# A change to a kernel

A Trainium2 kernel in raw Bass. Each change is traced through the code before it is run; then its result is given, and at the end why.

## The inputs

From the reference program:

~~~python
D_MODEL = 2048
BATCH = 1
SEQ = 256
DEPTH = 2
N_MIXERS = 4
EPS = 1e-6
SSM_D_INNER = 2 * D_MODEL
SSM_HEAD_DIM = 64
SSM_N_HEADS = SSM_D_INNER // SSM_HEAD_DIM
SSM_N_GROUPS = 8
SSM_HEADS_PER_GROUP = SSM_N_HEADS // SSM_N_GROUPS
SSM_D_STATE = 128
SSM_CONV = 4
SSM_CHUNK = 128
SSM_CONV_DIM = SSM_D_INNER + 2 * SSM_N_GROUPS * SSM_D_STATE
SSM_IN_DIM = SSM_D_INNER + SSM_CONV_DIM + SSM_N_HEADS
NSA_N_HEADS = 16
NSA_HEAD_DIM = D_MODEL // NSA_N_HEADS
NSA_KV_GROUPS = 4
NSA_HEADS_PER_GROUP = NSA_N_HEADS // NSA_KV_GROUPS
NSA_KV_DIM = NSA_KV_GROUPS * NSA_HEAD_DIM
NSA_CMP_STRIDE = 16
NSA_CMP_BLOCK = 2 * NSA_CMP_STRIDE
NSA_CMP_HIDDEN = 256
NSA_SEL_BLOCK = 64
NSA_TOP_N = 16
NSA_WINDOW = 512
NSA_Q_BLOCK = 32
NSA_IN_DIM = NSA_N_HEADS * NSA_HEAD_DIM + 6 * NSA_KV_DIM + 3 * NSA_N_HEADS
NSA_FORCE = 1e4
GDN_QK_HEADS = 16
GDN_V_HEADS = 32
GDN_HEAD_DIM = 128
GDN_KEY_DIM = GDN_QK_HEADS * GDN_HEAD_DIM
GDN_VAL_DIM = GDN_V_HEADS * GDN_HEAD_DIM
GDN_CONV = 4
~~~

The reference program's inputs, by name, type and shape:

~~~text
x: float32 [1, 256, 2048]
mix_norm: float32 [2, 2048]
ffn_norm: float32 [2, 2048]
ssm_w_in: float32 [1, 2048, 10304]
ssm_conv_w: float32 [1, 4, 6144]
ssm_conv_b: float32 [1, 6144]
ssm_dt_bias: float32 [1, 64]
ssm_a_log: float32 [1, 64]
ssm_d: float32 [1, 64]
ssm_norm: float32 [1, 4096]
ssm_w_out: float32 [1, 4096, 2048]
nsa_w_in: float32 [1, 2048, 5168]
nsa_q_norm: float32 [1, 128]
nsa_k_norm: float32 [1, 128]
nsa_cmp_pos: float32 [1, 32, 128]
nsa_cmp_k_w1: float32 [1, 4096, 256]
nsa_cmp_k_w2: float32 [1, 256, 128]
nsa_cmp_v_w1: float32 [1, 4096, 256]
nsa_cmp_v_w2: float32 [1, 256, 128]
nsa_w_out: float32 [1, 2048, 2048]
gdn_w_in: float32 [0, 2048, 12352]
gdn_conv_w: float32 [0, 4, 8192]
gdn_a_log: float32 [0, 32]
gdn_dt_bias: float32 [0, 32]
gdn_norm: float32 [0, 128]
gdn_w_out: float32 [0, 4096, 2048]
sgu_w_in: float32 [0, 2048, 8192]
sgu_norm: float32 [0, 4096]
sgu_w_s: float32 [0, 16, 128, 128]
sgu_b_s: float32 [0, 16, 128]
sgu_w_out: float32 [0, 4096, 2048]
ffn_w_gu: float32 [2, 2048, 11264]
ffn_conv_w: float32 [2, 3, 5632]
ffn_conv_b: float32 [2, 5632]
ffn_w_down: float32 [2, 5632, 2048]
~~~

## The kernel

This version passes the check below. Parts that the changes do not touch are left out, as marked.

~~~python
from contextlib import ExitStack
import numpy as np
import concourse.bass as bass
from concourse import mybir
P = 128
T = 256
L = 128
D_TILES = 2048 // P
RING = 4
UNIT = 8
WARM = 12
EPS = 1e-6
GROUPS = 8
GH = 8
HD = 64
XT_G = 4
HEADS = GROUPS * GH
S_TILES = XT_G * GROUPS
FFN_TILES = 5632 // P
KVG = 4
HPG = 4
NCMP = T // 16 - 1
CMP_L = 32
CMP_N = 2 * KVG * NCMP
KVS_ORDER = [0, 1, 2, 3, 8, 9, 10, 11, 4, 5, 6, 7, 12, 13, 14, 15]
CMP_GAPS = [3, 4, 5, 5, 6, 7, 8, 8, 9, 10, 11, 11, 12, 13, 14, 14]
SET_TILES = (0, 8, 4, 12)
# ... lines 28 to 33 stand in the diff
F32 = mybir.dt.float32
F32R = mybir.dt.float32r
ACT = mybir.ActivationFunctionType
# ... lines 37 to 42 left out
CONST = {}
_at = 0
for _name, _n in (("mix_norm", 2 * D_TILES), ("ffn_norm", 2 * D_TILES), ("ssm_conv_w", 6 * GROUPS * 4),
# ... lines 46 to 48 left out
    CONST[_name] = _at
    _at += _n
N_CONST = _at
class Phase:
    def __init__(self, before, blocks, tiles, dram, first_tile=0, per_body=2, banks=None, together=1, first_banks=None):
        self.unit0 = before.unit0 + before.units if before else -PLAIN_UNITS
        self.tile0 = before.tile0 + before.tiles if before else 0
# ... lines 56 to 61 left out
        self.banks = banks or [(self.tile0 + k + 1) % 2 for k in range(per_body)]
# ... lines 63 to 97 left out
def trunk(nc, x_in, consts_in, head_in, w_ssm_in, w_ssm_out, w_gu0, w_gu1, w_down0, w_down1, w_nsa_in,
          w_cmp, w_cmp2, w_nsa_out, out):
    ph = {}
    last = None
    for name, blocks, tiles, dram, *more in (
# ... lines 103 to 109 stand in the diff
            last = ph[name] = Woven(last, blocks, tiles, dram, [9 + m for m in KVS_ORDER], CMP_GAPS, w_cmp)
        else:
            last = ph[name] = Phase(last, blocks, tiles, dram, *more)
    order = list(ph)
    unit_sizes = [n for name in order for n in ph[name].sizes * ph[name].n][PLAIN_UNITS:]
    ctx = ExitStack()
    with ctx:
        def sb(name, shape, dt=F32, on=None):
            return (on or ctx).enter_context(nc.sbuf_tensor(name, shape, dt))
        def sem(name):
            return ctx.enter_context(nc.semaphore(name))
# ... lines 121 to 123 left out
        resid = sb("resid", [P, D_TILES, T])
        xn = sb("xn", [P, D_TILES, 2 * T], F32R)
        cst = sb("cst", [P, N_CONST])
        ones = sb("ones", [P, P])
        ident = sb("ident", [P, P])
# ... lines 129 to 133 left out
        def col(name, i=0):
            a = CONST[name] + i
            return cst[:, a:a + 1]
        with ExitStack() as st:
            with ExitStack() as st2:
                xsq = sb("xsq", [P, D_TILES, T], F32, st2)
# ... lines 140 to 142 left out
                wdt = sb("wdt", [P, D_TILES, HEADS], F32, st2)
# ... lines 144 to 167 left out
        with ExitStack() as st:
            with ExitStack() as st2:
                cin = [sb(f"cin{i}", [P, CMP_L * CMP_N], F32R, st2) for i in range(2)]
            o_nsa = sb("o_nsa", [P, D_TILES, 2 * T], F32R, st)
            kv = sb("kv", [P, 24, T], F32, st)
            q = sb("q", [P, D_TILES, T], F32, st)
# ... lines 174 to 176 left out
            gate = sb("gate", [P, T], F32, st)
            gate_t = sb("gate_t", [P, 2, 48], F32, st)
# ... lines 179 to 183 left out
            rst = sb("rst", [P, 4], F32, st)
            pr2 = sb("pr2", [P, 2, 2, 3 * L], F32, st)
            prc = sb("prc", [P, 3, 2, ROWS], F32, st)
# ... lines 187 to 192 left out
            cin_f = [q[:, 8 * i:8 * i + 8].rearrange("p a t -> p (a t)")[:, 0:CMP_L * KVG * NCMP].rearrange(
                "p (l g n) -> p l g n", l=CMP_L, g=KVG) for i in range(2)]
            kt = [kv[:, a:a + 4].rearrange("p a t -> p (a t)") for a in (12, 20)]
# ... lines 196 to 201 stand in the diff
            krc = sb("krc", [P, KVG * NCMP], F32, st)
            q_st, qsq = q[:, 0:HPG], q[:, HPG:2 * HPG]
            prs = [pr2[:, 0], pr2[:, 1], q[:, 13:16].rearrange("p a t -> p (a t)").rearrange("p (b n) -> p b n", b=2)]
            pts = [kv[:, 8:12].rearrange("p (b a) t -> p b (a t)", b=2), q[:, 9:13].rearrange("p (b a) t -> p b (a t)", b=2)]
            v_st = kv[:, 6:8].rearrange("p a t -> p (a t)")
        pick = ident[:].rearrange("p (h r) -> p h r", r=ROWS)[:, :, 0]
        def q_std_t(G):
            return ps[1 if is_body(G, KVG - 1) else 2][:, 480:480 + 2 * HPG]
        ps = [ctx.enter_context(nc.psum_tensor(f"ps{i}", [P, 2 * T], F32)) for i in range(4)]
# ... lines 211 to 226 left out
        tile_out = sem("tile_out")
# ... lines 228 to 248 left out
        cum_landed, ecum_ready, cum_masked, cex_ready = sem("cum_landed"), sem("ecum_ready"), sem("cum_masked"), sem("cex_ready")
        decay_ready, w_ready = sem("decay_ready"), sem("w_ready")
        xd_ready, y_done, yz_step, ysq_ready = sem("xd_ready"), sem("y_done"), sem("yz_step"), sem("ysq_ready")
# ... lines 252 to 257 stand in the diff
        chid_ready, cmp_copied, cmp_folded = sem("chid_ready"), sem("cmp_copied"), sem("cmp_folded")
        fold_zero, fold_half, fold_set = sem("fold_zero"), sem("fold_half"), sem("fold_set")
        kcmp_done, vcmp_done, kcmp_out, vcmp_out = sem("kcmp_done"), sem("vcmp_done"), sem("kcmp_out"), sem("vcmp_out")
# ... lines 261 to 264 left out
        gexp_ready, gsig_step, gt_done, gt_ready = sem("gexp_ready"), sem("gsig_step"), sem("gt_done"), sem("gt_ready")
        qsq_ready, qss_done, qstd_ready, rq_step = sem("qsq_ready"), sem("qss_done"), sem("qstd_ready"), sem("rq_step")
        qstd_turned = sem("qstd_turned")
        floor_set, mask_zero, mask_ready = sem("floor_set"), sem("mask_zero"), sem("mask_ready")
# ... lines 269 to 272 left out
        def loop(eng, first, n, body):
# ... lines 274 to 277 left out
            elif n - first > 2:
                with eng.Fori(first + 1, n) as i:
                    body(i)
        def bodies(eng, p, body):
            loop(eng, 0, p.n - 1, lambda i: body(i, (p.sizes * 3)[RING:]))
# ... lines 283 to 289 stand in the diff
        def crosses(p):
            return p.tile0 - PLAIN_TILES - (ph["kvs"].tiles if p.tile0 > ph["kvs"].tile0 else 0)
        def norm_weight(n, m):
            at = CONST["ffn_norm" if n % 2 else "mix_norm"] + n // 2 * D_TILES
            return cst[:, bass.ds(m + at, 1)]
# ... lines 295 to 305 left out
        def _(sp):
            def load(p):
                def body(i):
                    for v in range(p.body):
# ... lines 310 to 315 left out
                        if p is ph["kvs"]:
# ... lines 317 to 324 left out
            for c, (m0, m1) in enumerate(X_PIECES):
                sp.dma_start(resid[:, m0:m1], x_in[:, m0:m1]).then_inc(x_landed[c], 16)
# ... lines 327 to 331 left out
            p = ph["down1"]
            def store(m):
                sp.wait_ge(tile_out, p.tile0 + 1 + m)
                sp.dma_start(out[:, m], resid[:, m]).then_inc(out_stored, 16)
            loop(sp, 0, D_TILES, store)
            sp.wait_ge(out_stored, 16 * D_TILES)
        @block.scalar
        def _(act):
            act.dma_start(cst[:, 0:D_TILES], consts_in[:, 0:D_TILES]).then_inc(gains_landed, 16)
            act.wait_ge(eps_set, 1)
            act.activation(rstd[:, 0:2], eps[:], ACT.Sqrt)
            def round_unit(c, n, i=0, step=0):
# ... lines 344 to 349 left out
                act.activation(w_hi[:, slot, 0:n * P], raw[:, slot, 0:n * P], ACT.Copy).then_inc(unit_rounded, 1)
# ... lines 351 to 423 left out
            def scan_decay(g, half):
                act.wait_ge(cum_masked, g + 1)
                for h in DECAY_HEADS[half]:
                    for c in range(2):
                        last = act.activation(wcum[:, h, c], wcum[:, h, c], ACT.Exp, bias=tk[:, 2 + c, bass.ds(g * GH + h, 1)])
# ... lines 429 to 474 left out
            def weighted(n, m, p):
                act.wait_ge(tile_out, p.tile0 + 1 + m)
                act.activation(xn[:, bass.ds(m, 1), 0:T], resid[:, bass.ds(m, 1)], ACT.Copy, scale=norm_weight(n, m)).then_inc(xn_rounded, 1)
            def out_tiles(p, n):
                def body(i, nxt):
                    for v in range(p.body):
# ... lines 481 to 486 left out
                        if v in p.ends(i) and p is not ph["down1"]:
# ... lines 488 to 491 left out
                if n < 4:
                    weighted(n, D_TILES - 1, p)
            def ffn(l, p_gu, p_down):
                def body(j, nxt):
                    jj = j + l * FFN_TILES
                    gate_at = 2 if is_body(j, 0) else 1
                    for v in range(4):
# ... lines 499 to 503 left out
                        if v == gate_at + 1:
                            act.wait_ge(tile_out, p_gu.tile0 + 1 + 2 * j)
                            act.wait_ge(gate_act, jj)
                            act.activation(gcv[:], gpad[:, 2:2 + T], ACT.Identity,
                                           scale=cst[:, bass.ds(j * 3 + (CONST["ffn_conv_w"] + 3 * l * FFN_TILES + 2), 1)],
                                           bias=cst[:, bass.ds(j + (CONST["ffn_conv_b"] + l * FFN_TILES), 1)]).then_inc(gconv_begun, 1)
# ... lines 510 to 513 left out
                        if v == 3:
                            take_cross(p_gu, j, 1)
                            act.wait_ge(h_formed, jj + 1)
                            act.activation(hid[:, bass.ds(j, 1), 0:T], up[:].rearrange("p (o t) -> p o t", o=1), ACT.Copy).then_inc(hid_rounded, 1)
# ... lines 518 to 520 left out
            ffn(0, ph["gu0"], ph["down0"])
            def plain_tiles(p, body_extra=None):
                def body(i, nxt):
                    for v in range(p.body):
                        round_unit(p.unit0 + RING + v, nxt[v], i, p.body)
                        if v == 2 and p is ph["kvc"] and is_body(i, 0):
                            stream_std(2)
                        if v in p.ends(i):
                            take_cross(p, i, p.ends(i)[v])
# ... lines 530 to 538 stand in the diff
                               cin_f[i].rearrange("p l g n -> p l (g n)"), ACT.Copy).then_inc(cin_rounded, 1)
            def key_squares(n):
                act.wait_ge(cin_ready, 1)
                act.wait_ge(ksq_ready, n)
                act.wait_ge(tile_out, ph["kvs"].tile0 + 4 * n + 4)
                for a in range(2 * KVG):
                    last = act.activation(kt_sq[:, a * P:(a + 1) * P], kt[n][:, a * P:(a + 1) * P], ACT.Square, accum_out=krs[:, 2 * KVG * n + a:2 * KVG * n + a + 1])
                last.then_inc(ksq_ready, 1)
            def key_std():
                act.wait_ge(ksq_ready, 2)
                act.activation(krs[:], krs[:], ACT.Sqrt, scale=1.0 / P, bias=eps[:, 0:1]).then_inc(kstd_ready, 1)
            def keys_out():
                act.wait_ge(kqn_ready, 1)
                for n in range(2):
                    for t in range(2):
                        act.wait_ge(k_turned, 2 * n + t + 1)
                        act.activation(keys[n][:, :, t * L:(t + 1) * L], ps[TURN_BANKS[2 * n + t]][:].rearrange("p (g k) -> p g k", g=KVG),
                                       ACT.Copy, scale=kqn[:]).then_inc(k_ready, 1)
            def cmp_copy(i):
                act.wait_ge(unit_used, p.unit0 + p.inner_at[8 * i + 7] + 1)
                act.wait_ge(cin_ready, 2)
                act.activation(halves[i], ps[7][0:CMP_N, 0:T], ACT.Copy).then_inc(cmp_copied, 1)
# ... lines 561 to 564 left out
            p = ph["kvs"]
# ... lines 566 to 575 left out
            def exps(G, h):
                u = slot_of(G, h)
                act.wait_ge(nm_ready, G * HPG + (h + 1))
                for b in range(3):
                    for c in range(2):
                        rows = prc[:, u, c, 0:NCMP] if b == 0 else prs[u][:, b - 1, 0:L] if c == 0 else prs[u][:, b - 1, L:3 * L]
                        last = act.activation(rows, rows, ACT.Exp, scale=rq[:, c, h:h + 1],
                                              bias=nm[:, h, 2 * b + c:2 * b + c + 1], accum_out=den[:, h, 2 * b + c:2 * b + c + 1])
                last.then_inc(exp_done, 1)
            def pt0_copy(G, h):
                act.wait_ge(turned_p, G * HPG + (h + 1))
                act.activation(pts[h % 2][:, 0, 0:3 * L], ps[6][:, 0:3 * L], ACT.Copy)
                act.activation(pts[h % 2][0:ROWS + NCMP, 0, 3 * L:4 * L], ps[6][0:ROWS + NCMP, 3 * L:4 * L], ACT.Copy).then_inc(pt0_ready, 1)
            def o_round(G, h):
                act.wait_ge(o_done, G * HPG + (h + 1))
                act.activation(o_nsa[:, bass.ds(G * HPG + h, 1), 0:T].rearrange("p o (c l) -> p (o c) l", c=2), out_banks(G, h),
                               ACT.Copy).then_inc(o_rounded, 1)
# ... lines 593 to 611 left out
            def q_body(g):
                p = ph["q"]
                for v in range(p.body):
# ... lines 615 to 617 left out
                    if not is_body(g, 0):
                        if not is_body(g, 1):
                            before(g - 2, v)
# ... lines 621 to 626 stand in the diff
                    elif v == 4:
# ... lines 628 to 633 stand in the diff
                o_round(G - 1, 2)
                query_roots(G)
                exps(G, 0)
# ... lines 637 to 655 left out
            out_tiles(ph["nsa_out"], 3)
            ffn(1, ph["gu1"], ph["down1"])
        @block.tensor
        def _(pe):
            def gemm_unit(p, i, v, x, n=T):
                k, cut = p.plan(i)[v]
                k0, slot = sum(p.cuts[:cut]), (p.unit0 + v) % RING
                t = p.tile0 + k
                acc = bank(p, i, k)
                before = p.bank_age
                if p is ph["q"] and is_body(i, 0) and k < 2:
                    pe.wait_ge(tile_out, ph["kvs"].tile0 + 8)
                elif p.first_banks and is_body(i, 1):
                    pe.wait_ge(tile_out, p.tile0)
                elif cut == 0 and not (p.first_banks and is_body(i, 0)) and (not isinstance(i, int) or t + i * p.per_body >= before):
                    pe.wait_ge(tile_out, t - before + 1 + i * p.per_body)
                pe.wait_ge(unit_split, p.unit0 + v + 1 + i * p.body)
                blocks(acc, x, range(k0, k0 + p.sizes[v]), slot, p.blocks, n)
            def blocks(acc, x, kbs, slot, n_blocks, n=T, quarters=False, b0=0, last=True):
                for b, kb in enumerate(kbs, b0):
                    cols = slice(b * P, (b + 1) * P)
                    if quarters and kb % 4 == 0:
                        pe.wait_ge(xn_ready, kb // 4 + 1)
                    pe.matmul(acc[:, n:2 * n], w_lo[:, slot, cols], x[:, kb, 0:n], start=(kb == 0), stop=False, skip_group_check=True)
                    mm = pe.matmul(acc[:, 0:2 * n], w_hi[:, slot, cols], x[:, kb, 0:2 * n], start=False, stop=(kb == n_blocks - 1),
                                   skip_group_check=True)
                if last:
                    mm.then_inc(unit_used, 1)
            def cmp_unit(p, v, u):
                i, slot = u // 8, (p.unit0 + v) % RING
                if u % 8 == 0:
                    pe.wait_ge(cin_ready, i + 1)
# ... lines 688 to 690 left out
                for b in range(4):
# ... lines 692 to 695 left out
                    mm = pe.matmul(acc, rows, lo, start=False, stop=(l == CMP_L - 1))
                mm.then_inc(unit_used, 1)
            def cmp_fold(i):
# ... lines 699 to 701 left out
                for f in range(2):
                    mm = pe.matmul(ps[FOLD_BANK][:, f * KVG * NCMP:(f + 1) * KVG * NCMP], halves[i][:, f * P:(f + 1) * P],
# ... lines 704 to 721 left out
            def gemm(p, x, first=0, n=T):
                def body(i):
                    for v in range(p.body):
                        gemm_unit(p, i, v, x, n)
                loop(pe, first, p.n, body)
# ... lines 727 to 731 left out
            for c, (m0, m1) in enumerate(X_PIECES):
                pe.wait_ge(xsq_ready, c + 1)
                for m in range(m0, m1):
                    mm = pe.matmul(ps[2][m % 4 * ROWS:(m % 4 + 1) * ROWS, 0:T], ones[:, 0:ROWS], xsq[:, m], start=(m < 4), stop=(m >= D_TILES - 4))
# ... lines 736 to 746 left out
            for kb in range(1, D_TILES):
                mm = plain_block(kb)
            mm.then_inc(tile0_done, 1)
            pe.wait_ge(wdt_landed, 16)
            for kb in range(D_TILES):
                mm = pe.matmul(ps[4][kb % 2 * HEADS:(kb % 2 + 1) * HEADS, 0:T], wdt[:, kb], xg[kb // 4][:, kb % 4],
# ... lines 753 to 760 left out
            def turn_dt():
                pe.wait_ge(ncum_ready, 1)
                pe.wait_ge(wend_ready, 1)
                for a, src in enumerate((wcum[0:HEADS, 4, 0], wcum[0:HEADS, 4, 1], wcum[0:HEADS, 6, 0], wcum[0:HEADS, 6, 1],
                                         wcum[0:HEADS, 7, 0])):
                    mm = pe.transpose(ps[3][:, a * HEADS:(a + 1) * HEADS], src, ident[0:HEADS, 0:HEADS])
# ... lines 767 to 779 left out
            def scan_y(g):
# ... lines 781 to 783 left out
                for h in range(GH):
# ... lines 785 to 788 left out
                    mm = pe.matmul(y[:, L:T], xw[:, xh], cex[:, h], start=False, stop=True)
                mm.then_inc(y_done, 1)
# ... lines 791 to 795 left out
            def ssm_body(g, scan=True):
                for v in range(0 if scan else 4, p.body):
                    gemm_unit(p, g, v, xn)
# ... lines 799 to 802 left out
                    elif v == 15:
# ... lines 804 to 819 left out
            gemm(p, y_ssm, first=1)
            def ffn(l, p_gu, p_down):
                gemm_first(1 + 2 * l, p_gu)
                for j in (1, 2):
                    for v in range(p_gu.body):
                        gemm_unit(p_gu, j, v, xn)
                spacer(3, ssq[:])
                gemm(p_gu, xn, first=3)
# ... lines 828 to 830 left out
                        pe.wait_ge(hid_ready, l * FFN_TILES + sum(p_down.cuts[:c + 1]))
                    gemm_unit(p_down, 0, v, hid)
                gemm(p_down, hid, first=1)
# ... lines 834 to 840 stand in the diff
                if u == 0 and n < 3:
                    pe.wait_ge(tile_out, p.tile0 + (-1, 0, 4)[n])
                elif u == 0:
                    pe.wait_ge(k_ready, 2)
                pe.wait_ge(unit_split, p.unit0 + v + 1)
                for b in range(2):
                    kb = 2 * u + b
                    hi, lo = (w[:, slot].rearrange("p (m k n) -> p m k n", m=4, k=2)[:, :, b] for w in (w_hi, w_lo))
                    for t, acc in enumerate(accs):
                        x_hi, x_lo = (xn[:, kb, a + t * L:a + (t + 1) * L] for a in (0, T))
                        pe.matmul(acc, x_hi, lo, start=(kb == 0), stop=False, skip_group_check=True)
                        pe.matmul(acc, x_hi, hi, start=False, stop=False, skip_group_check=True)
                        mm = pe.matmul(acc, x_lo, hi, start=False, stop=(kb == D_TILES - 1), skip_group_check=True)
                mm.then_inc(unit_used, 1)
            def turn_keys():
                pe.wait_ge(kt_ready, 1)
                for n in range(2):
                    for t in range(2):
                        for g in range(KVG):
                            mm = pe.transpose(ps[TURN_BANKS[2 * n + t]][:, g * L:(g + 1) * L], kt[n][:, (t * KVG + g) * P:(t * KVG + g + 1) * P],
                                              ident[:])
                        mm.then_inc(k_turned, 1)
            p = ph["kvs"]
            steps = {9: lambda: cmp_fold(0), 10: turn_keys}
            for v in range(p.body):
                if p.order[v][0] is None:
                    cmp_unit(p, v, p.order[v][1])
                else:
# ... lines 869 to 874 stand in the diff
                pe.wait_ge(chid_ready, 2)
                for m in range(2):
                    mm = pe.matmul(ps[6][:, 0:KVG * NCMP], w2[:, m], chid[:, m], start=(m == 0), stop=(m == 1))
                mm.then_inc(kcmp_done, 1)
                for g in range(KVG):
                    for m in range(2):
                        mm = pe.matmul(ps[7][0:NCMP, g * P:(g + 1) * P], chid[:, 2 + m, g * NCMP:(g + 1) * NCMP], w2[:, 2 + m],
# ... lines 882 to 891 stand in the diff
                pe.wait_ge(qsq_ready, HPG * (G + 1))
                if not is_body(G, 0):
                    pe.wait_ge(pt0_ready, HPG * G - 1)
                for h in range(HPG):
                    mm = pe.matmul(ps[6][h * ROWS:(h + 1) * ROWS, 0:T], ones[:, 0:ROWS], qsq[:, h], start=True, stop=True)
                mm.then_inc(qss_done, 1)
            def turn_query_roots(G):
# ... lines 899 to 901 left out
                for c in range(2):
                    mm = pe.matmul(q_std_t(G)[:, c * HPG:(c + 1) * HPG], psq[:, c * L:(c + 1) * L], pick, start=True, stop=True)
                mm.then_inc(qstd_turned, 1)
            def scores(G, h):
# ... lines 906 to 908 left out
                pe.wait_ge(tile_out, ph["q"].tile0 + (h + 1) + G * HPG)
# ... lines 910 to 913 left out
                mm = pe.matmul(ps[3][:, L:3 * L], q_st[:, h, L:T], kvf[:, bass.ds((G + 16) * T, T)], start=True, stop=True)
                mm.then_inc(scores_done, 1)
            def turn_probs(G, h):
# ... lines 917 to 920 left out
                for b in range(2):
                    for a in range(3):
                        mm = pe.transpose(ps[6 + b][:, a * L:(a + 1) * L], prs[u][:, b, a * L:(a + 1) * L], ident[:])
                    if b == 0:
                        pe.transpose(ps[6][0:ROWS + NCMP, 3 * L:4 * L], prc[:, u].rearrange("p c n -> p (c n)")[:, 0:ROWS + NCMP], ident[:])
                mm.then_inc(turned_p, 1)
            def outputs(G, h):
# ... lines 928 to 931 left out
                if not isinstance(G, int) or 1 <= G * HPG + h < D_TILES - 1:
# ... lines 933 to 936 left out
                for c in range(2):
                    at = slice(c * ROWS, c * ROWS + NCMP)
                    mm = pe.matmul(o[:, c], vcs[at], pth[at, 0, 3 * L:4 * L], start=False, stop=True)
                mm.then_inc(o_done, 1)
# ... lines 941 to 1025 left out
        def _(dve):
            TT, TS, STT = dve.tensor_tensor, dve.tensor_scalar, dve.scalar_tensor_tensor
# ... lines 1028 to 1144 left out
            def scan_yz(g):
                dve.wait_ge(y_done, g + 1)
                dve.wait_ge(xd_ready, g + 1)
                for b in range(2):
                    pair = yz[:, 2 * b:2 * b + 2].rearrange("p a t -> p (a t)")
                    last = TT(pair, ps[2 + b][:], pair, ALU.add)
# ... lines 1151 to 1154 left out
            def scan_norm(g):
# ... lines 1156 to 1158 left out
                for t in range(XT_G):
                    last = STT(yz[:, t], yz[:, t], cst[:, bass.ds(g * XT_G + (CONST["ssm_norm"] + t), 1)], grs[:], ALU.mult, ALU.mult)
# ... lines 1161 to 1212 left out
            def out_tiles(p, n):
                def body(i, nxt):
                    for v in range(p.body):
# ... lines 1216 to 1225 left out
                        if v in p.ends(i):
# ... lines 1227 to 1230 left out
                            if p is ph["down1"]:
                                dve.wait_ge(unit_used, p.unit0 + v + 1 + i * p.body)
                                TT(row, row, bank(p, i, k)[:, T:2 * T], ALU.add).then_inc(resid_step, 1)
                                dve.wait_ge(resid_step, RESID[p.tile0] + k + 1 + i * p.per_body)
                                TT(row, bank(p, i, k)[:, 0:T], row, ALU.add).then_inc(tile_out, 1)
                                continue
                            dve.wait_ge(cross_copied, crosses(p) + k + 1 + i * p.per_body)
                            TT(row, row, cross[:, t], ALU.add).then_inc(resid_step, 1)
                            dve.wait_ge(resid_step, RESID[p.tile0] + k + 1 + i * p.per_body)
                            TT(row, bank(p, i, k)[:, 0:T], row, ALU.add).then_inc(tile_out, 1)
                bodies(dve, p, body)
                if n < 4:
                    weighted_rest(n, D_TILES - 1)
            RESID = {ph[a].tile0: D_TILES * n for n, a in enumerate(("ssm_out", "down0", "nsa_out", "down1"))}
            def ffn(l, p_gu, p_down):
                dve.memset(gpad[:, 0:2], 0.0).then_inc(gpad_set, 1)
                dve.wait_ge(gpad_set, l + 1)
                def body(j, nxt):
                    jj = j + l * FFN_TILES
                    gate_at = 2 if is_body(j, 0) else 1
                    for v in range(4):
# ... lines 1252 to 1257 left out
                        if v == gate_at + 1:
                            dve.wait_ge(gconv_begun, jj + 1)
                            for a in (1, 0):
                                STT(gcv[:], gpad[:, a:a + T], cst[:, bass.ds(j * 3 + (CONST["ffn_conv_w"] + 3 * l * FFN_TILES + a), 1)],
                                    gcv[:], ALU.mult, ALU.add).then_inc(gtap, 1)
                                if a:
                                    dve.wait_ge(gtap, jj * 2 + 1)
                        if v == 3:
                            dve.wait_ge(hid_ready, jj)
                            tile_sum(p_gu, j, 1, up[:])
                            dve.wait_ge(tile_out, p_gu.tile0 + 2 + j * 2)
                            dve.wait_ge(gate_act, jj + 1)
                            TT(up[:], up[:], gact[:], ALU.mult).then_inc(h_formed, 1)
# ... lines 1271 to 1276 left out
            ffn(0, ph["gu0"], ph["down0"])
            def plain_tiles(p, dst):
                def body(i, nxt):
                    for v in range(p.body):
                        split_unit(p.unit0 + RING + v, nxt[v], i, p.body)
                        if v == 2 and p is ph["kvc"] and is_body(i, 0):
                            stream_rstd(2)
                        if v in p.ends(i):
# ... lines 1285 to 1291 stand in the diff
                for half in range(2):
                    a = CONST["pos"] + 16 * half
                    last = TT(cin_f[i][:, 16 * half:16 * half + 16, g],
                              kv[:, 4 * i + g].rearrange("p (n l) -> p l n", l=16)[:, :, half:half + NCMP],
                              cst[:, a:a + 16].unsqueeze(2).broadcast_to([P, 16, NCMP]), ALU.add)
                if g == KVG - 1:
                    last.then_inc(cin_formed, 1)
            def cin_rest(i):
# ... lines 1300 to 1302 left out
                TT(both[:, :, n:2 * n], cin_f[i].rearrange("p l g n -> p l (g n)"), both[:, :, 0:n].bitcast(F32), ALU.subtract).then_inc(cin_ready, 1)
            def set_out(n, v):
                dve.wait_ge(unit_used, p.unit0 + v + 1)
                for t in range(2):
                    dst = kt[n].rearrange("p (t g n) -> p t g n", t=2, g=KVG)[:, t] if n < 2 else kvt[:, :, 2 * (n - 2) + t]
                    TS(dst, ps[SET_BANKS[n][t]][:].rearrange("p (g n) -> p g n", g=KVG), rst[:, 2 * t:2 * t + 1], None,
                       ALU.mult).then_inc(tile_out, 2)
            def scale_keys():
# ... lines 1311 to 1313 left out
                for n in range(2):
                    rows = kt[n].rearrange("p (a n) -> p a n", n=P)
                    last = TT(rows, rows, krs[:, 2 * KVG * n:2 * KVG * (n + 1)].unsqueeze(2).broadcast_to([P, 2 * KVG, P]), ALU.mult)
                last.then_inc(kt_ready, 1)
            p = ph["kvs"]
# ... lines 1319 to 1330 left out
            def mask(G, h):
# ... lines 1332 to 1335 left out
                elif h or not is_body(G, 0):
                    dve.wait_ge(turned_p, G * HPG + (h - 1))
                TT(prc[:, u, :, 0:NCMP], ps[2][:, 0:2 * (NCMP + L)].rearrange("p (c n) -> p c n", c=2)[:, :, 0:NCMP], mskc[:], ALU.add).then_inc(cmp_masked, 1)
                for b in range(2):
                    for c, cut in enumerate((slice(0, L), slice(L, 3 * L))):
                        at = cut.start + (0 if b else (c + 1) * NCMP)
                        last = dve.tensor_tensor_reduce(prs[u][:, b, cut], ps[2 + b][:, at:at + (c + 1) * L], msk[:, cut], 1.0, NEG,
                                                        ALU.add, ALU.max, mx[:, h, 2 * b + 2 + c:2 * b + 3 + c])
                last.then_inc(masked, 1)
                dve.wait_ge(cmp_masked, G * HPG + (h + 1))
                dve.tensor_reduce(mx[:, h, 0:2], prc[:, u, :, 0:NCMP + 1], AX.X, ALU.max).then_inc(cmp_max, 1)
            def shift(G, h):
# ... lines 1348 to 1353 left out
                STT(nm[:, h].rearrange("p (b c) -> p b c", b=3), mx[:, h].rearrange("p (b c) -> p b c", b=3), -1.0,
                    rq[:, :, h:h + 1].rearrange("p c o -> p o c").broadcast_to([P, 3, 2]), ALU.mult, ALU.mult).then_inc(nm_ready, 1)
            def normalise(G, h):
# ... lines 1357 to 1363 left out
                TT(cf[:, h].rearrange("p (b c) -> p b c", b=3), den[:, h].rearrange("p (b c) -> p b c", b=3),
                   gate_t[:].rearrange("p c (b h) -> p b c h", b=3)[:, :, :, bass.ds(H, 1)].rearrange("p b c o -> p b (c o)"),
                   ALU.mult).then_inc(cf_ready, 1)
# ... lines 1367 to 1369 left out
                for c, cut in enumerate((slice(0, L), slice(L, 3 * L))):
                    rows = prs[u][:, :, cut]
                    last = TT(rows, rows, by_c[:, 1:3, c:c + 1].broadcast_to([P, 2, (c + 1) * L]), ALU.mult)
                last.then_inc(probs_ready, 1)
# ... lines 1374 to 1399 left out
            def q_body(g):
# ... lines 1401 to 1406 left out
                for v in range(p.body):
# ... lines 1408 to 1422 left out
                    elif v == 5:
                        dve.wait_ge(kstd_ready, 2)
                        dve.reciprocal(krc[:], krc[:]).then_inc(krs_ready, 1)
                        dve.wait_ge(krs_ready, 2)
# ... lines 1427 to 1440 stand in the diff
                mask(G, 0)
                normalise(G - 1, 3)
                shift(G, 0)
# ... lines 1444 to 1470 left out
            out_tiles(ph["nsa_out"], 3)
            ffn(1, ph["gu1"], ph["down1"])
        @block.gpsimd
        def _(pool):
            pool.memset(ones[:], 1.0).then_inc(ones_set, 1)
            pool.memset(ident[:], 0.0).then_inc(ident_zero, 1)
            pool.wait_ge(ident_zero, 1)
            pool.affine_select(out=ident[:], in_=ident[:], compare_op=ALU.not_equal, fill=1.0, base=0, pattern=[[-1, P]],
                               channel_multiplier=1).then_inc(ident_set, 1)
            def stream_squares(n, p):
                def ready(m):
                    pool.wait_ge(tile_out, p.tile0 + 1 + m)
                def add(m):
                    ready(m)
                    row = resid[:, bass.ds(m, 1)].rearrange("p o t -> p (o t)")
                    pool.wait_ge(ssq_step, D_TILES * (n - 1) + m)
                    pool.tensor_tensor(psq[:], row, row, ALU.mult).then_inc(sq_formed, 1)
                    pool.wait_ge(sq_formed, (D_TILES - 1) * (n - 1) + m)
                    pool.tensor_tensor(ssq[:], ssq[:], psq[:], ALU.add).then_inc(ssq_step, 1)
                ready(0)
                pool.tensor_tensor(ssq[:], resid[:, 0], resid[:, 0], ALU.mult).then_inc(ssq_step, 1)
                loop(pool, 1, D_TILES, add)
# ... lines 1493 to 1497 left out
            def sum_squares(g):
                pool.wait_ge(ysq_ready, g + 1)
                pool.tensor_tensor(xdt[:, 0], xdt[:, 0], xdt[:, 1], ALU.add).then_inc(sq_half, 1)
                pool.wait_ge(sq_half, g + 1)
                pool.tensor_tensor(xdt[:, 0, 0:T], xdt[:, 0, 0:T], xdt[:, 0, T:2 * T], ALU.add).then_inc(sq_summed, 1)
            def scan(g):
# ... lines 1504 to 1511 left out
                pool.tensor_tensor(yz[:], xf[:], cst[:, bass.ds(g * XT_G + CONST["ssm_d"], XT_G)].unsqueeze(2).broadcast_to([P, XT_G, T]),
                                   ALU.mult).then_inc(xd_ready, 1)
                def mask(c):
                    return pool.affine_select(out=wcum[:, :, c], in_=wcum[:, :, c], compare_op=ALU.is_ge, fill=NEG, base=0,
                                              pattern=[[0, GH], [1, L]], channel_multiplier=-1)
# ... lines 1517 to 1520 left out
                pool.tensor_tensor(cex[:], cex[:], sbt[:, L:2 * L].unsqueeze(1).broadcast_to([P, GH, L]), ALU.mult).then_inc(cex_ready, 1)
# ... lines 1522 to 1527 left out
            for a in (0, 2 * L):
                pool.affine_select(out=msk[:, a:a + L], in_=msk[:, a:a + L], compare_op=ALU.is_ge, fill=NEG, base=0,
                                   pattern=[[-1, L]], channel_multiplier=1)
            pool.affine_select(out=mskc[:], in_=mskc[:], compare_op=ALU.is_ge, fill=NEG, base=-(CMP_L - 1),
                               pattern=[[L, 2], [-16, NCMP]], channel_multiplier=1).then_inc(mask_ready, 1)
            pool.memset(fold[:], 0.0).then_inc(fold_zero, 1)
            pool.wait_ge(fold_zero, 1)
            pool.affine_select(out=fold[:], in_=fold[:], compare_op=ALU.not_equal, fill=1.0, base=0, pattern=[[-1, KVG * NCMP]],
                               channel_multiplier=1).then_inc(fold_half, 1)
# ... lines 1537 to 1542 stand in the diff
                pool.tensor_copy(v_st, kvt[:, bass.ds(G, 1)].rearrange("p o a d -> p (o a d)"))
                pool.tensor_copy(vcs[:], vcn[:, bass.ds(G, 1)].rearrange("p o d -> p (o d)")).then_inc(staged, 1)
            def query_squares(g):
                for h in range(HPG):
                    pool.wait_ge(tile_out, ph["q"].tile0 + (h + 1) + g * HPG)
                    pool.wait_ge(qss_done, g)
                    pool.tensor_tensor(qsq[:, h], q_st[:, h], q_st[:, h], ALU.mult).then_inc(qsq_ready, 1)
# ... lines 1550 to 1554 left out
            pool.wait_ge(tile_out, ph["kvs"].tile0 + ph["kvs"].tiles)
# ... lines 1556 to 1561 left out
            stream_squares(3, ph["nsa_out"])
# ... lines 1563 to 1570 left out
def kernel(**inputs):
# ... lines 1572 to 1586 left out
    nq = D_TILES * P
# ... lines 1588 to 1621 left out
~~~

## The check

Each version is built for the chip and then run in the instruction-level simulator with its race detector on. The run must end, and the outputs must be finite and agree with the reference within bounds. A version can fail by a data race, a semaphore race, a deadlock, NaN or inf, wrong values, a read of memory that it has not written, or a refusal by the build. The simulator fills memory that was never written with NaN and refuses most reads of bytes that still belong to an earlier tile.

## Change 1, to the kernel above

~~~diff
--- before.py
+++ after.py
@@ -28,6 +28,8 @@
 SET_BANKS = ((3, 4), (0, 1), (3, 4), (2, 5))
 TURN_BANKS = (2, 5, 0, 1)
 FOLD_BANK = 6
+GATE_BANK = 3
+GCOLS = 64
 NEG = -1e30
 FLOOR = -1e20
 ROWS = 32
@@ -103,7 +105,7 @@
             ("ssm", 16, 80, w_ssm_in, 1, 10, [1, 5, 6, 7, 0]),
             ("ssm_out", 32, 16, w_ssm_out, 0, 4, [1, 5, 6, 7], 4),
             ("gu0", 16, 88, w_gu0, 0, 2, None, 2, [3, 4]), ("down0", 44, 16, w_down0, 0, 2),
-            ("kvc", 16, 8, w_nsa_in, 1, 2, None, 2, [3, 4]), ("gates", 16, 1, w_nsa_in, 0, 1), ("kvs", 16, 16, w_nsa_in),
+            ("kvc", 16, 8, w_nsa_in, 1, 2, None, 2, [3, 4]), ("kvs", 16, 16, w_nsa_in),
             ("q", 16, 16, w_nsa_in, 25, HPG), ("nsa_out", 16, 16, w_nsa_out, 0, 4, [0, 1, 2, 3], 4),
             ("gu1", 16, 88, w_gu1, 0, 2, None, 2, [5, 6]), ("down1", 44, 16, w_down1, 0, 2)):
         if name == "kvs":
@@ -196,6 +198,7 @@
             kt_sq = q[:, 4:8].rearrange("p a t -> p (a t)")
             kcsq = q[:, 8, 0:KVG * NCMP]
             halves = [q[0:CMP_N, 9 + i] for i in range(2)]
+            wg, gsel = q[:, 11:15].rearrange("p a t -> p (a t)").rearrange("p (k c) -> p k c", c=GCOLS), q[:, 15, 0:48]
             fold = sb("fold", [P, KVG * NCMP], F32, st)
             krs = sb("krs", [P, 4 * KVG], F32, st)
             keys = [kc[:, :, NCMP:], kv[:, 16:20]]
@@ -252,6 +255,8 @@
         sq_half, sq_summed = sem("sq_half"), sem("sq_summed")
         gss_done, gstd_ready, grs_ready = sem("gss_done"), sem("gstd_ready"), sem("grs_ready")
         yn_ready, y_rounded, y_ready = sem("yn_ready"), sem("y_rounded"), sem("y_ready")
+        wg_landed, wg_scaled, gates_done, gate_copied = sem("wg_landed"), sem("wg_scaled"), sem("gates_done"), sem("gate_copied")
+        gsel_zero, gsel_half, gsel_set = sem("gsel_zero"), sem("gsel_half"), sem("gsel_set")
         gpad_set, gconv_begun, gtap, gate_act = sem("gpad_set"), sem("gconv_begun"), sem("gtap"), sem("gate_act")
         h_formed, hid_rounded, hid_ready = sem("h_formed"), sem("hid_rounded"), sem("hid_ready")
         w2_landed, cin_formed, cin_rounded, cin_ready = sem("w2_landed"), sem("cin_formed"), sem("cin_rounded"), sem("cin_ready")
@@ -283,7 +288,7 @@
             end = p.unit0 + p.units - p.body + RING
             body(p.n - 1, [unit_sizes[w] if w < len(unit_sizes) else 0 for w in range(end, end + p.body)])
         SCALED, n_scaled = {}, 0
-        for name in ("gu0", "kvc", "gates", "q", "gu1"):
+        for name in ("gu0", "kvc", "q", "gu1"):
             SCALED[ph[name].tile0] = n_scaled
             n_scaled += ph[name].tiles
         XN_READY = [4, 4 + D_TILES, 4 + 2 * D_TILES, 4 + 3 * D_TILES]
@@ -530,9 +535,6 @@
                 bodies(act, p, body)
             act.dma_start(w2[:], w_cmp2).then_inc(w2_landed, 16)
             plain_tiles(ph["kvc"])
-            plain_tiles(ph["gates"])
-            act.wait_ge(tile_out, ph["gates"].tile0 + 1)
-            act.activation(gate[:], gate[:], ACT.Exp, scale=-1.0).then_inc(gexp_ready, 1)
             def cin_round(i):
                 act.wait_ge(cin_formed, i + 1)
                 act.activation(cin[i][:, 0:CMP_L * CMP_N].rearrange("p (l n) -> p l n", l=CMP_L)[:, :, 0:KVG * NCMP],
@@ -621,6 +623,8 @@
                         attend(g - 1, v)
                     elif v == 0:
                         cmp_silu(1)
+                        act.wait_ge(gates_done, 1)
+                        act.activation(gate[:], ps[GATE_BANK][:, 0:T], ACT.Copy).then_inc(gate_copied, 1)
                     elif v == 2:
                         act.wait_ge(kcmp_done, 1)
                         act.activation(kcsq, ps[6][:, 0:KVG * NCMP], ACT.Square).then_inc(ksq_ready, 1)
@@ -628,6 +632,11 @@
                         act.wait_ge(kss_done, 1)
                         act.activation(krc[:], ps[6][:, P:P + KVG * NCMP], ACT.Sqrt, scale=1.0 / P,
                                        bias=eps[:, 0:1]).then_inc(kstd_ready, 1)
+                    elif v == 6:
+                        act.wait_ge(gt_done, 1)
+                        for c in range(2):
+                            last = act.activation(gate_t[:, c], ps[7][:, c * 48:(c + 1) * 48], ACT.Exp, scale=rst[:, 2 * c:2 * c + 1])
+                        last.then_inc(gexp_ready, 1)
             def late_round(u):
                 round_unit(ph["nsa_out"].unit0 + RING + u, UNIT)
             def last_heads(G):
@@ -834,7 +843,13 @@
             ffn(0, ph["gu0"], ph["down0"])
             gemm_first(2, ph["kvc"])
             gemm(ph["kvc"], xn, first=1)
-            gemm(ph["gates"], xn)
+            def gate_products():
+                pe.wait_ge(wg_scaled, 1)
+                pe.wait_ge(tile_out, ph["kvs"].tile0 + 12)
+                for kb in range(D_TILES):
+                    a = kb % 2 * GCOLS
+                    mm = pe.matmul(ps[GATE_BANK][a:a + GCOLS, 0:T], wg[:, kb], resid[:, kb], start=(kb < 2), stop=(kb >= D_TILES - 2))
+                mm.then_inc(gates_done, 1)
             def set_unit(p, v, k, c):
                 n, u, slot = k // 4, k % 4 * 2 + c, (p.unit0 + v) % RING
                 accs = [ps[a][:].rearrange("p (m n) -> p m n", m=4) for a in SET_BANKS[n]]
@@ -869,6 +884,7 @@
                     set_unit(p, v, *p.order[v])
                 if v in p.ends(0) and p.ends(0)[v] in steps:
                     steps[p.ends(0)[v]]()
+            gate_products()
             cmp_fold(1)
             def compressed():
                 pe.wait_ge(w2_landed, 16)
@@ -882,10 +898,11 @@
                                        start=(m == 0), stop=(m == 1))
                 mm.then_inc(vcmp_done, 1)
             def turn_gates():
-                pe.wait_ge(gexp_ready, 1)
+                pe.wait_ge(gate_copied, 1)
+                pe.wait_ge(gsel_set, 1)
                 pe.wait_ge(vcmp_out, 1)
                 for c in range(2):
-                    mm = pe.transpose(ps[7][:, c * 48:(c + 1) * 48], gate[0:48, c * L:(c + 1) * L], ident[0:48, 0:48])
+                    mm = pe.matmul(ps[7][:, c * 48:(c + 1) * 48], gate[:, c * L:(c + 1) * L], gsel, start=True, stop=True)
                 mm.then_inc(gt_done, 1)
             kvf, kcf = kv[:].rearrange("p a t -> p (a t)"), kc[:].rearrange("p g n -> p (g n)")
             def query_sums(G):
@@ -1285,7 +1302,6 @@
                             tile_sum(p, i, p.ends(i)[v], dst(i * p.per_body + p.ends(i)[v]))
                 bodies(dve, p, body)
             plain_tiles(ph["kvc"], lambda m: kv[:, bass.ds(m, 1)].rearrange("p o t -> p (o t)"))
-            plain_tiles(ph["gates"], lambda m: gate[:])
             TT(kqn[:], col("k_norm"), col("q_norm"), ALU.mult).then_inc(kqn_ready, 1)
             def cin_form(i, g):
                 dve.wait_ge(tile_out, ph["kvc"].tile0 + 8)
@@ -1427,14 +1443,15 @@
                         by_group = [a.rearrange("p (g n) -> p g n", g=KVG) for a in (ps[6][:, 0:KVG * NCMP], krc[:])]
                         STT(kc[:, :, 0:NCMP], by_group[0], kqn[:], by_group[1], ALU.mult, ALU.mult).then_inc(k_ready, 1)
                     elif v == 6:
-                        dve.wait_ge(gt_done, 1)
-                        TS(gate_t[:].rearrange("p c h -> p (c h)"), ps[7][:, 0:96], 1.0, None, ALU.add).then_inc(gsig_step, 1)
+                        dve.wait_ge(mask_ready, 1)
+                        dve.memset(prc[:], FLOOR).then_inc(floor_set, 1)
+                        dve.wait_ge(floor_set, 1)
+                    elif v == 7:
+                        dve.wait_ge(gexp_ready, 1)
+                        TS(gate_t[:], gate_t[:], 1.0, None, ALU.add).then_inc(gsig_step, 1)
                         dve.wait_ge(gsig_step, 1)
                         dve.reciprocal(gate_t[:], gate_t[:]).then_inc(gt_ready, 1)
-                        dve.wait_ge(mask_ready, 1)
                         dve.wait_ge(gt_ready, 1)
-                        dve.memset(prc[:], FLOOR).then_inc(floor_set, 1)
-                        dve.wait_ge(floor_set, 1)
             def late_split(u):
                 split_unit(ph["nsa_out"].unit0 + RING + u, UNIT)
             def last_heads(G):
@@ -1537,6 +1554,17 @@
             pool.wait_ge(fold_half, 1)
             pool.affine_select(out=fold[:], in_=fold[:], compare_op=ALU.not_equal, fill=1.0, base=-KVG * NCMP, pattern=[[-1, KVG * NCMP]],
                                channel_multiplier=1).then_inc(fold_set, 1)
+            pool.dma_start(wg, w_nsa_in[0].rearrange("p (k c) -> p k c", c=P)[:, :, 0:GCOLS]).then_inc(wg_landed, 16)
+            pool.memset(gsel, 0.0).then_inc(gsel_zero, 1)
+            pool.wait_ge(gsel_zero, 1)
+            pool.affine_select(out=gsel, in_=gsel, compare_op=ALU.not_equal, fill=-1.0, base=0, pattern=[[-1, 48]],
+                               channel_multiplier=1).then_inc(gsel_half, 1)
+            pool.wait_ge(gsel_half, 1)
+            pool.affine_select(out=gsel, in_=gsel, compare_op=ALU.not_equal, fill=-1.0, base=-GCOLS, pattern=[[-1, 48]],
+                               channel_multiplier=1).then_inc(gsel_set, 1)
+            pool.wait_ge(wg_landed, 16)
+            a = CONST["mix_norm"] + D_TILES
+            pool.tensor_tensor(wg, wg, cst[:, a:a + D_TILES].unsqueeze(2).broadcast_to([P, D_TILES, GCOLS]), ALU.mult).then_inc(wg_scaled, 1)
             pool.wait_ge(k_ready, 4)
             def stage(G):
                 pool.wait_ge(o_done, G * HPG)
~~~

### Trace

1. Hunks in order.
   - New constants `GATE_BANK = 3` and `GCOLS = 64`.
   - Phase table: `gates` leaves (1 tile, 2 units), so tile0 drops by 1 and unit0 by 2 for kvs, q, nsa_out, gu1 and down1.
   - New views: `wg` on `q[:, 11:15]`, `gsel` on `q[:, 15, 0:48]`.
   - Seven new semaphores; `SCALED` loses gates.
   - ScalarE: the gates tile and its Exp go. A copy of bank 3 into `gate` is added at v 0 of q body 0, and an Exp into `gate_t` at v 6.
   - TensorE: `gate_products` into bank 3; `turn_gates` becomes a matmul against `gsel` into bank 7.
   - VectorE: gates tile goes; v 6 keeps the `prc` fill; a new v 7 does 1+x and the reciprocal.
   - GpSimd: DMA into `wg`, two selects on `gsel`, then scaling of `wg`.

2. Tile numbering. ssm 80, ssm_out 16, gu0 88 and down0 16 put kvc at 200. Then kvs moves from 209 to 208, q from 225 to 224, and gu1 from 241 to 240. `set_unit` waits `p.tile0 + (-1, 0, 4)[n]`. Set 0 now waits for 207, seven of eight kvc tiles. Does that free banks 3 and 4? kvc uses them only as `first_banks`, its tiles 0 and 1, finished at count 202, so yes. Set 1 needs banks 0 and 1 and waits for 208, all of kvc. Set 2 waits for 212, set 0 evacuated. The waits close.

3. Bank parity. The default is `(tile0 + k + 1) % 2`, so q's first tile moves from bank 0 to bank 1, and gu1 swaps likewise. Body 0 of q waits `kvs.tile0 + 8` for k < 2, which covers both banks of set 1. `q_std_t` uses bank 1 in the last group; `query_sums` waits `qsq_ready` of `HPG * (G + 1)`, and each of those increments follows the tile's `tile_out`. So the last q tiles are evacuated whichever bank they used. gu1 has `first_banks` and body 1 waits `tile_out, p.tile0`. `bank_age` is in left-out lines.

4. Arithmetic of the gates. The products use raw `resid` with `wg` scaled by mix_norm at offset D_TILES, the second mixer norm. Even kb fill rows 0–63 and odd kb rows 64–127. `gsel` holds -1 at p = j and at p = j + 64, so the matmul adds both halves, negates and transposes. The Exp with `rst[:, 2c]` uses the same column as `set_out` for chunk c, giving exp(-rstd·g); adding 1 and inverting is the sigmoid. Shapes agree: 16 × 64 = 1024 = four rows of 256. Columns 48–63 meet zero rows of `gsel`.

5. PSUM of bank 3. Starts at kb 0 and 1 touch quadrants 0–1 and 2–3. The Trainium skill's PSUM page says first_mm clears bits over the bank and the quadrants written, so neither start clears the other's bits. The previous tenant, set 2, is read by two increments of 2 each, up to `kvs.tile0 + 12`, which `gate_products` waits for; set 3 is in banks 2 and 5. The next use, `scores`, follows `turn_gates`, which waits `gate_copied`. Bank 3 closes.

6. Bank 7 and the VectorE order. `turn_gates` still waits `vcmp_out`. ScalarE waits `gt_done` and reads the 96 columns; VectorE waits `gexp_ready` at v 7. q bodies have 4 × 2 = 8 units, so v 7 exists. `mask_ready` and `floor_set` still precede the masks, and `gt_ready` is still waited. `rst` was written before `set_out`, and `gates_done` follows set 2's `tile_out`, so the Exp reads finished values.

7. Who else owns `q[:, 11:15]` and `q[:, 15]`? `cin_f[1]` is `q[:, 8:16]` flattened, first `CMP_L*KVG*NCMP` = 32·4·15 = 1920 elements. Rows 8–14 take 1792 of those, and row 15 takes elements 0–127. So `cin_f[1]` covers all of `wg` and all of `gsel`. `kt_sq` (rows 4–7), `kcsq` (row 8) and `halves` (rows 9 and 10) do not reach row 11.

8. When is `cin_f[1]` live? `cin_form(i, g)` on VectorE writes it after `tile_out` reaches kvc.tile0 + 8 = 208. `cin_round(1)` on ScalarE reads it, and `cin_rest(1)` reads it again before `cin_ready` reaches 2. The other overlays respect this: `key_squares` waits `cin_ready, 1` before `kt_sq` over `cin_f[0]`, and `cmp_copy` waits `cin_ready, 2` before `halves` over `cin_f[1]`.

9. Does GpSimd wait likewise? The chain before the new DMA is: mask selects, `fold` memset, `fold_zero`, `fold_half`, the select ending in `fold_set`, then `pool.dma_start(wg, ...)`. `fold_zero` and `fold_half` come from GpSimd itself. None depends on `cin_ready` or on kvs. The next wait that concerns kvs work, `pool.wait_ge(k_ready, 4)`, stands after the whole new block. `wg_landed`, `gsel_zero` and `gsel_half` are its own increments too.

10. Could lines 1522 to 1527 hold such a wait? They are left out. They precede the masks and `fold`, whose buffers do not need `cin_f` to be dead; `fold` is a separate allocation. Nothing printed makes GpSimd depend on `cin_ready`. On the printed lines the DMA may start any time after GpSimd finishes its masks.

11. First-trip consequence. With GpSimd ahead, the DMA fills `wg` and the select fills `gsel` before or while VectorE forms group g of `cin_f[1]`. VectorE's writes, `TT(cin_f[i][:, 16*half:...], ...)`, have no wait on `wg_landed`, `wg_scaled` or `gsel_set`. The DMA has no wait on `cin_ready`. Writes by two agents to the same bytes, and ScalarE's read in `cin_round(1)`, are unordered. If VectorE lands later, `gate_products` would also multiply compressed-key inputs as weights, and the GpSimd scaling could alter `cin_f[1]` before it is rounded.

12. Later overlays. `prs[2]` on `q[:, 13:16]` and `pts[1]` on `q[:, 9:13]` come with the heads; those follow `gt_ready`, hence `gt_done` and `gates_done`, so `wg` and `gsel` are dead by then. These close.

13. Deadlock check. In the new block `wg_scaled` and `gsel_set` depend only on GpSimd, and `gate_products` waits for `wg_scaled` and for set 2. GpSimd reaches the block before waiting for `k_ready` 4. No cycle appears.

14. Weighing. Banks, counts, operands and algebra close. The unclosed place is `wg` and `gsel` over live `cin_f[1]`: no printed wait orders the DMA and GpSimd writes against VectorE's forming and ScalarE's rounding. A race report would come ahead of any value comparison. The remaining doubt is the left-out stretch on GpSimd. The forecast is a data race.

Verdict before the run: it fails with a data race (chance of passing: 27 in 100).

### Result

The version failed with a data race.

~~~text
RaceCondition: Single-core race (core 0)
WRITE(q) without proper synchronization with prior op WRITE(q) that updates wg_landed to 16, but this WRITE only waited on wg_landed >= 0. The prior op is SDMA packets on SWDGE queue 0 (qPoolDynamic) engines 0,1,2,3,4,5,6,7,8,9,10,11,12,13,14,15 (#17 on engine 0).
Prior Instruction I-13681 :  PL DMACopy out=[dt.float32@q_set+2816:[[4096, 128], [64, 16], [1, 64]]] in=[dt.float32@w_nsa_in_set:[[128, 2048], [1, 1], [1, 64]]] queue=qPoolDynamic mode=Copy oob_is_err=True cce_op=AluOpType.bypass single_packet=False ant_dge_precooked=False  update:S[wg_landed]+=16
Current Instruction I-12228 : DVE TensorTensor wait:S[tile_out]>=208 out=[dt.float32@q_set+2048:[[4096, 128], [60, 16], [1, 15]]] in=[dt.float32@kv_set+1024:[[6144, 128], [1, 16], [16, 15]], dt.float32@cst_set+722:[[754, 128], [1, 16], [0, 15]]] op=AluOpType.add 
~~~

## Trying a fix

Steps 9 and 11 found it: DMA I-13681 fills `wg` while I-12228, `cin_form`, writes the same `q` bytes after only `tile_out>=208`. The repair must hold GpSimd until `cin_ready` is 2, ahead of the DMA, which also covers the `gsel` memset.

~~~diff
--- before.py
+++ after.py
@@ -1555,4 +1555,5 @@
             pool.affine_select(out=fold[:], in_=fold[:], compare_op=ALU.not_equal, fill=1.0, base=-KVG * NCMP, pattern=[[-1, KVG * NCMP]],
                                channel_multiplier=1).then_inc(fold_set, 1)
+            pool.wait_ge(cin_ready, 2)
             pool.dma_start(wg, w_nsa_in[0].rearrange("p (k c) -> p k c", c=P)[:, :, 0:GCOLS]).then_inc(wg_landed, 16)
             pool.memset(gsel, 0.0).then_inc(gsel_zero, 1)
~~~

`cin_ready` at 2 follows the last read of `cin_f[1]` and, through the rounding, ScalarE's read. The later compressed-key units of TensorE already wait for that count before `gate_products`, so no cycle appears, and `fold_set` stays ahead of the new wait. The remaining risk is a hidden fault in the new gate path: an overlay of `q` in left-out lines, or a reader of `gate`. The printed lines show none, so a pass is likely. Chance of passing: 83 in 100.

The patched version failed with a data race.

~~~text
PsumBankConflict: PSUM bank conflict (core 0): Activation READ(ps0) and the earlier PE WRITE(ps0) both use PSUM bank 0, partitions 0-31, and nothing orders them: the earlier instruction is PE instruction #9699 and engine Activation is only synchronized with PE instructions through #9683. Two engines may not access one 2048-byte PSUM bank within the same 32-partition quadrant at the same time, reads included and whether or not their bytes overlap (here partitions 0-127 on PE and 0-127 on Activation): the bank is one single-ported RAM per partition and the hardware does not arbitrate. On trn2 the NEFF runs to completion and NRT reports TRAINIUM_NC_ERROR_TYPE_PSUM_COLLISION (NRT_EXEC_COMPLETED_WITH_ERR, code 1004), a colliding read can return corrupted data and a colliding Activation or DVE write is mostly dropped; measured for every pairing of a PE write, an Activation read or write and a DVE read or write in one block, clean across quadrants and across banks. Order the two with a semaphore wait, or put them on different banks. (neuron-cc's scheduler fences such pairs, in a pass concou
~~~

### A second try, on top of the first

The first race is gone; another fault that it hid shows. ScalarE reads `ps0`, ordered only through TensorE #9683, but TensorE wrote `ps0` up to #9699; the text is cut at its end. Removing the `gates` line from the table made q's `tile0` 224, so `(tile0 + k + 1) % 2` puts its last tile in bank 0 instead of 1. `nsa_out` starts in bank 0. The clash is likely with `nsa_out`'s first unit, running while ScalarE takes the cross part of q's last tile. Tile 240 likely waits for count 239, while q's last tile makes 240. The repair must restore q's bank order; the table serves both engines at once. Step 3 weighed this parity without `nsa_out`. `gu1` body 1 waits for all of `nsa_out`.

~~~diff
--- before.py
+++ after.py
@@ -107,5 +107,5 @@
             ("gu0", 16, 88, w_gu0, 0, 2, None, 2, [3, 4]), ("down0", 44, 16, w_down0, 0, 2),
             ("kvc", 16, 8, w_nsa_in, 1, 2, None, 2, [3, 4]), ("kvs", 16, 16, w_nsa_in),
-            ("q", 16, 16, w_nsa_in, 25, HPG), ("nsa_out", 16, 16, w_nsa_out, 0, 4, [0, 1, 2, 3], 4),
+            ("q", 16, 16, w_nsa_in, 25, HPG, [0, 1]), ("nsa_out", 16, 16, w_nsa_out, 0, 4, [0, 1, 2, 3], 4),
             ("gu1", 16, 88, w_gu1, 0, 2, None, 2, [5, 6]), ("down1", 44, 16, w_down1, 0, 2)):
         if name == "kvs":
~~~

Banks 0 and 1 again alternate from q's first tile, as before the change, so the last tile ends in bank 1 and `nsa_out` may open bank 0 early. The `ssm` line gives five banks for ten tiles, so a shorter list should cycle. The risks are the left-out lines that form `bank_age` and `bank`, and the swapped banks of `gu1` and `down1`, which now match `gu0` and `down0`. A pass is likely. Chance of passing: 77 in 100.

The patched version passed the check.

The run confirms that the two lines together satisfy the check, though not on a chip. They cure both races and keep the new gate path. The weight DMA gives up its overlap with the forming of `cin_f[1]`. The clashing unit and the cycling of `[0, 1]` were guesses at left-out lines; the pass supports them without proving them. In the first forecast, "compressed-key units" are value units. In the second, "must restore" is too strong: by the message, a wait that orders the two accesses would do as well as different banks. `gu1` and `down1` pass with swapped banks.

## Why change 1 failed

An engine's write and a DMA's write of the same bytes need proper synchronization between them: the first message faults this pair for lacking it, and the Trainium skill's overview page calls unsynced concurrent access to the same memory a real hazard. On the printed lines, no GpSimd write touched rows 11 to 15 of `q` before the change.

On a chip, if the DMA lands first, compression inputs formed from `kv` rows 4 to 7 replace gate weights. If it lands after the add but before `cin_rest(1)` is done, it spoils those inputs.

The second fault falls under the rule that its message states, and the skill's PSUM page with it: two engines on one bank and quadrant need an order, reads included. A `tile_out` count protects a bank only if it reaches the bank's last tile. Before change 1 the odd `tile0` likely gave that, by leaving bank 0 one tile earlier.

The trace in hindsight. The forecast was right, and by the real cause of the first race. Steps 7 to 9 decided it: the 1920-element overlay, then the GpSimd chain that holds no `cin_ready`.

Step 14 is too broad in saying that banks close, for the second run found a bank race. Step 3 looked at how q and `gu1` begin and at `q_std_t`, and left out the handover from q to `nsa_out`.

Step 2 is false where it says "gu1 from 241 to 240": q and `nsa_out` have 16 tiles each, so 240 is `nsa_out`, and `gu1` goes from 257 to 256. The swap that step 3 draws for `gu1` still holds, and the patched version keeps it and passes.

Step 10 rested on left-out lines 1522 to 1527; the first result settles that they hold no wait ordering the DMA after the add. Step 11 is wrong to call the contents of `cin_f[1]` compressed-key inputs. `cin_form(1, g)` reads `kv[:, 4 * i + g]`, rows 4 to 7, and with keys placed before values, as `chid[:, 2 + m]` suggests, these are the value inputs. The gate values of step 4 are borne out by the patched version in the simulator only.

To carry over. When a change lays new scratch over rows of a shared buffer, work out in elements which older views cover those rows, and, for each view used before the new scratch, look on the new writer's own queue for a wait that comes, directly or through other waits, after its last use. Waits that the queue satisfies by its own increments do not hold it behind other engines' work. When a change shifts a count from which banks are chosen, recheck each handover from one phase to the next, above all to a phase whose banks are fixed.
